# A change to a kernel

A Trainium2 kernel in Tile for eight cores. Each change is traced through the code before it is run; then its result is given, and at the end why.

## The inputs

From the reference program:

~~~python
D_MODEL = 2048
BATCH = 1
SEQ = 256
DEPTH = 1
N_META = 16
HEAD_DIM = 64
MIX_WIDTH = D_MODEL
RWKV_WIDTH = MIX_WIDTH // 2
SB_WIDTH = MIX_WIDTH - RWKV_WIDTH
RWKV_HEADS = RWKV_WIDTH // HEAD_DIM
SB_HEADS = SB_WIDTH // HEAD_DIM
DECAY_LORA = 64
ICLR_LORA = 64
GATE_LORA = 160
RWKV_COLS = 3 * RWKV_WIDTH + DECAY_LORA + ICLR_LORA + GATE_LORA
SB_COLS = 3 * SB_WIDTH
IN_COLS = RWKV_COLS + SB_COLS
D_FF = ((8 * D_MODEL // 3 + 255) // 256) * 256
CONV_WIDTH = 3
SB_BLOCK = 128
DEEPNORM_ALPHA = (2.0 * DEPTH) ** 0.25
DEEPNORM_BETA = (8.0 * DEPTH) ** -0.25
LN_EPS = 1e-5
GN_EPS = 64e-5
RMS_EPS = 1e-6
kernel_name = "hymba_rwkv7_stickbreak_deepnorm_convffn"
_first_inputs = setup_float32
_narrow_inputs = setup_float32
~~~

## The kernel

This version passes the check below. Parts that the changes do not touch are left out, as marked.

~~~python
import math
import ml_dtypes
import numpy as np
import concourse.bass as bass
import concourse.tile as tile
from concourse import mybir
AF = mybir.ActivationFunctionType
OP = mybir.AluOpType
BF = mybir.dt.bfloat16
F32 = mybir.dt.float32
GR = [list(range(8))]
T = 272
T0 = 14
N1 = T - T0
ALPHA = 2.0 ** 0.25
LAM = math.exp(-0.5)
CH = [(0, 96), (96, 192), (192, 272)]
D_FF = 5632
FF = 704
def input_shard_spec():
    A = ("core_a", "core_b", "hbm")
    return {
        "rwkv_w0": (None, A), "rwkv_a0": (None, A), "rwkv_k_k": (None, A), "rwkv_k_a": (None, A),
        "rwkv_gn_g": (None, A), "rwkv_gn_b": (None, A), "sb_norm_g": (None, A),
        "rwkv_w2": (None, None, A), "rwkv_a2": (None, None, A), "rwkv_g2": (None, None, A),
        "rwkv_r_k": (None, A, None), "w_out": (None, None, A),
        "ffn_conv_w": (None, None, A), "ffn_conv_b": (None, A), "ffn_w_down": (None, A, None),
    }
class _Consts:
    def __init__(self):
        self.cols, self.off, self.n = [], {}, 0
    def add(self, name, a):
        b = np.zeros((128, a.shape[1]), np.float32)
        b[: a.shape[0]] = a
        self.off[name] = (self.n, a.shape[1])
        self.cols.append(b)
        self.n += a.shape[1]
    def table(self):
        return np.concatenate(self.cols, axis=1)
# ... lines 40 to 68 left out
def kernel(tc, ins, outs):
    _kernel(tc, ins, outs)
def _kernel(tc, ins, outs, dbg=None):
    nc = tc.nc
    V, S, G, P = nc.vector, nc.scalar, nc.gpsimd, nc.tensor
# ... lines 74 to 77 left out
    with tc.sbuf_pool(name="sb", bufs=1) as pool, tc.psum_pool(name="ps", bufs=1) as pp, tc.manual_schedule():
        def sb(name, shape, dt=BF, tag=None, bufs=None):
            if tag is None:
                return pool.tile(shape, dt, name=name)
            return pool.tile(shape, dt, name=name, tag=tag, bufs=bufs)
        def ps(shape=(128, 512), dt=F32, tag="ps"):
            return pp.tile(list(shape), dt, name=tag, tag=tag, bufs={"ps": 4, "pz": 2, "pj": 2}[tag])
        def dump(name, ap):
            if dbg is not None and name in dbg:
                nc.sync.dma_start(out=dbg[name][:], in_=ap)
        pid = nc.sync.partition_id()
# ... lines 89 to 95 left out
        rA, rB, rC, rD = sb("rA", [32, 128]), sb("rB", [32, 128]), sb("rC", [64, 128]), sb("rD", [32, 128])
# ... lines 97 to 99 left out
        CF = sb("cf", [128, cf.n], F32)
# ... lines 101 to 105 left out
        W = {}
        Wall = sb("Wall", [128, 6, 16, 128], tag="big", bufs=1)
        CB = sb("cb", [128, cb.n])
        def loadw(n, o):
            W[n] = Wall[:, len(W)]
            nc.sync.dma_start(out=W[n], in_=w_in[:, bass.ds(pid * 128 + o, 128)].rearrange("(k p) n -> p k n", p=128))
        C = lambda n: CB[0:96 if n[0] in "ml" else 128, cb.off[n][0]: cb.off[n][0] + cb.off[n][1]]
        Cf = lambda n: CF[:, cf.off[n][0]: cf.off[n][0] + cf.off[n][1]]
        idt = sb("idt", [128, 128])
        ident = idt[:]
        G.memset(ident, 1.0)
        G.affine_select(ident, ident, [[1, 128]], OP.is_equal, 0.0, base=0, channel_multiplier=-1)
# ... lines 118 to 128 left out
        G.dma_start(out=rB[0:3, :], in_=mu[0, 0:3072].rearrange("(k c) -> k c", c=1024)[:, bass.ds(pidg * 128, 128)])
        G.dma_start(out=rB[3:5, :], in_=mu[0, 3072:3328].rearrange("(k p) -> k p", p=128))
        for r, n in ((5, "rwkv_w0"), (6, "rwkv_a0"), (7, "rwkv_k_k"), (8, "rwkv_k_a")):
            G.dma_start(out=rB[r:r + 1, :], in_=ins[n][0:1, :])
        G.dma_start(out=rB[9:10, 0:32], in_=mu[0:1, 3328:3360])
        G.dma_start(out=w2a2[0:64, :], in_=ins["rwkv_w2"][0])
        G.dma_start(out=w2a2[64:128, :], in_=ins["rwkv_a2"][0])
# ... lines 136 to 142 left out
        loadw("sv", 5408)
        nc.sync.dma_start(out=rD[0:1, :], in_=ins["rwkv_r_k"][0:1, :, :].rearrange("a h d -> a (h d)"))
        for r, n in ((1, "rwkv_gn_g"), (2, "rwkv_gn_b"), (3, "sb_norm_g")):
            nc.sync.dma_start(out=rD[r:r + 1, :], in_=ins[n][0:1, :])
        g2 = sb("g2", [128, 2, 128])
        nc.sync.dma_start(out=g2[:, 0, :], in_=ins["rwkv_g2"][0, 0:128, :])
        nc.sync.dma_start(out=g2[0:32, 1, :], in_=ins["rwkv_g2"][0, 128:160, :])
        wo = sb("wo", [128, 16, 256])
        nc.sync.dma_start(out=wo[:], in_=ins["w_out"][0].rearrange("(k p) n -> p k n", p=128))
        nc.sync.dma_start(out=rC[0:16, :], in_=ins["ln1_g"][0, :].rearrange("(k p) -> k p", p=128))
        nc.sync.dma_start(out=rC[16:32, :], in_=ins["ln1_b"][0, :].rearrange("(k p) -> k p", p=128))
        for i in range(3):
            nc.sync.dma_start(out=rC[32 + 6 * i: 37 + 6 * i, :], in_=ins["ffn_conv_w"][0, i, 0:640].rearrange("(k p) -> k p", p=128))
            nc.sync.dma_start(out=rC[37 + 6 * i: 38 + 6 * i, 0:64], in_=ins["ffn_conv_w"][0, i:i + 1, 640:704])
        nc.sync.dma_start(out=rC[50:55, :], in_=ins["ffn_conv_b"][0, 0:640].rearrange("(k p) -> k p", p=128))
        nc.sync.dma_start(out=rC[55:56, 0:64], in_=ins["ffn_conv_b"][0:1, 640:704])
        nc.sync.dma_start(out=rC[56:58, :], in_=ins["ln1_g"][0, bass.ds(pid * 256, 256)].rearrange("(k p) -> k p", p=128))
        wu = sb("wu", [128, 16, 1408])
        w_up = ins["ffn_w_up"][0]
        nc.sync.dma_start(out=wu[:, :, 0:704], in_=w_up[:, bass.ds(pid * FF, FF)].rearrange("(k p) n -> p k n", p=128))
        nc.sync.dma_start(out=wu[:, :, 768:1408], in_=w_up[:, bass.ds(pid * FF + D_FF, 640)].rearrange("(k p) n -> p k n", p=128))
        nc.sync.dma_start(out=wu[:, :, 704:768], in_=w_up[:, bass.ds(pid * FF + D_FF + 640, 64)].rearrange("(k p) n -> p k n", p=128))
        st = sb("st", [128, 9, 6], F32)
        mv = sb("mv", [128, 3, 2], F32)
        rstd = sb("rstd", [128, 3], F32)
        nmr = sb("nmr", [128, 3], F32)
        def rs_nm(i):
            S.activation(rstd[:, i:i + 1], mv[:, i, 1:2], AF.Ln, bias=eps[:, 0:1])
            S.activation(rstd[:, i:i + 1], rstd[:, i:i + 1], AF.Exp, scale=-0.5)
        def nrm(i, *aps):
            V.scalar_tensor_tensor(nmr[:, i:i + 1], mv[:, i, 0:1], -1.0, rstd[:, i:i + 1], OP.mult, OP.mult)
            for ap in aps:
                V.tensor_scalar(ap, ap, rstd[:, i:i + 1], nmr[:, i:i + 1], OP.mult, OP.add)
        hTf = sb("hT", [128, 16, T + 2], tag="hT", bufs=1)
        hT = hTf[:, :, 2:T + 2]
        TP = 288
        cs = sb("cs", [128, 3, 97], F32)
        sg = sb("sg", [128, TP], F32)
        km, rm = sb("km", [128, TP], F32), sb("rm", [128, TP], F32)
        rn, aa = sb("rn", [128, TP], F32, "q1", 1), sb("aa", [128, TP], F32)
        vm = sb("vm", [128, TP])
        for t_ in (sg, km, rm, rn, aa, vm):
            G.memset(t_[:, T:TP], 0.0)
        V.memset(cs[:, :, 0:1], 0.0)
        wm = ps(tag="pj")
# ... lines 188 to 206 left out
        mp = ps(tag="pj")
        P.matmul(mp[:, 0:2], lhsT=Cf("avg8"), rhs=me[:], start=True, stop=True)
        rp = ps([128, 1024], BF, "pz")
# ... lines 210 to 218 left out
        KT = ((0, 3), (3, 6), (6, 9), (9, 13), (13, 16))
        pts = []
        for i, (k0, k1) in enumerate(KT):
            pt = ps([128, 4, 256], BF, "ps" if i < 4 else "pj")
# ... lines 223 to 225 left out
        wm = ps(tag="pz")
# ... lines 227 to 241 left out
        pm = ps([128, 1024], BF, "pz")
# ... lines 243 to 261 left out
        rp2 = ps([128, 1024], BF, "pj")
# ... lines 263 to 269 left out
        colD = sb("colD", [128, 32], F32)
        colC = sb("colC", [128, 64], F32)
        def allgather(dst, src, pat="R p f -> S p R f"):
            with tc.collective(replica_groups=GR, shared_outs=[dst], sems=1) as cc:
                (r,) = cc.sems
                inc = cc.remote_dma_broadcast_einops(dst, src, remote_sem=r, repeat=pat)
                cc.wait_inc(r, inc, acquire=[dst])
        def proj(a, w, lo, n, ks=range(16)):
            for k in ks:
                P.matmul(a[0:n, 0:T], lhsT=w[:, k, lo:lo + n], rhs=hT[:, k, :], start=k == 0, stop=k == 15)
            return a
        def mixa(t, a, i, n, eng):
            if eng == "act":
                S.activation(t[0:n, 0:T], a[0:n, 0:T], AF.Identity, scale=omm[0:n, i:i + 1])
            else:
                V.tensor_scalar(t[0:n, 0:T], a[0:n, 0:T], omm[0:n, i:i + 1], None, OP.mult)
        def mixb(t, a, i, n, o=None):
            o = t if o is None else o
            m = colB[0:n, i:i + 1] if i < 5 else colD[0:n, 4:5]
            V.scalar_tensor_tensor(o[0:n, 1:T], a[0:n, 0:T - 1], m, t[0:n, 1:T], OP.mult, OP.add)
# ... lines 290 to 294 left out
        VK = (0, 128, 144)
        def projs():
            for n, dst in (("sq", qT), ("sk", kT)):
                a = ps(tag="pj")
# ... lines 299 to 304 left out
                a = ps(tag="pj")
# ... lines 306 to 311 left out
            a = ps(tag="pj")
# ... lines 313 to 316 left out
        def attn():
            HD = (slice(0, 64), slice(64, 128))
            z, e, s0, A0 = [], [], [], []
            W1 = T + 160
            def scores(d, st):
                a = ps(tag="pz")
                P.matmul(a[:, 0:T], lhsT=kT[d, 0:128], rhs=qT[d, :], start=True, stop=False)
                P.matmul(a[:, T:T + 144], lhsT=kT[d, 128:256], rhs=qT[d, 128:T], start=False, stop=False)
                P.matmul(a[:, T + 144:W1], lhsT=kT[d, 144:272], rhs=qT[d, 256:T], start=False, stop=st)
                return a
            def mask(t):
                for o in (0, T):
                    G.affine_select(t[:, o:o + 128], t[:, o:o + 128], [[1, 128]], OP.is_gt, 0.0, base=0, channel_multiplier=-1)
                l = t[:, T + 144:W1]
                G.affine_select(l, l, [[1, 16]], OP.is_gt, 0.0, base=112, channel_multiplier=-1)
                G.affine_select(l, l, [[0, 16]], OP.is_ge, 0.0, base=-112, channel_multiplier=1)
# ... lines 333 to 338 left out
            def relu(h):
                S.activation(e[h][:], z[h][:, 0:W1], AF.Relu, scale=-1.0, bias=eps[:, 4:5])
            def smax(h):
                V.tensor_tensor(s0[h][:], z[h][:, 0:W1], e[h][:], OP.max)
                mask(s0[h])
# ... lines 344 to 359 left out
            Z = []
# ... lines 361 to 373 left out
            po = ps(tag="pz")
# ... lines 375 to 383 left out
            pv = ps(tag="pj")
# ... lines 385 to 393 left out
        sproj, sattn = projs(), attn()
        def pump(which="ab"):
            if "a" in which:
                next(sproj, None)
            if "b" in which:
                next(sattn, None)
# ... lines 400 to 405 left out
        pg = ps(tag="pj")
        lo_ = sb("lo", [128, 2, 34], F32)
        lgo = sb("lgo", [128, 2, 34])
        G.memset(lgo[:, 1, :], 0.0)
        GN = ((128, 128), (256, 32))
# ... lines 411 to 422 left out
        px = ps(tag="pz")
        P.matmul(px[:, 0:T], lhsT=w2a2[0:64, :], rhs=la[0:64, :], start=True, stop=True)
        S.activation(sg[:, 0:T], px[:, 0:T], AF.Sigmoid, bias=colB[:, 5:6])
        pa = ps(tag="pz")
# ... lines 427 to 438 left out
        ar = proj(ps(), W["r"], 0, 128, range(13))
        pk = ps(tag="pz")
        P.matmul(pk[:, 0:T], lhsT=C("blk"), rhs=ksq[:], start=True, stop=True)
        proj(ar, W["r"], 0, 128, range(13, 16))
        E = sb("E", [128, 3, 97], F32)
# ... lines 444 to 447 left out
        t1 = sb("t1", [128, TP], F32)
        G.tensor_scalar(t1[:], aa[:], colB[:, 8:9], omm[:, 6:7], OP.mult, OP.add)
        kp = sb("kp", [128, TP], F32)
        G.tensor_tensor(kp[:], km[:], t1[:], OP.mult)
        S.activation(rn[:, 0:T], rn[:, 0:T], AF.Ln)
        S.activation(rn[:, 0:T], rn[:, 0:T], AF.Exp, scale=-0.5, bias=eps[:, 3:4])
        mixa(rm, ar, 0, 128, "act")
        r3 = lambda ap: ap.rearrange("p (c t) -> p c t", c=3)
        G.tensor_tensor(r3(aa[:]), r3(aa[:]), Ei[:], OP.mult)
        kE, kA = sb("kE", [128, TP], F32), sb("kA", [128, TP], F32)
        KR = sb("KR", [128, 2, TP])
        BK = sb("BK", [128, 2, TP])
        V.scalar_tensor_tensor(r3(kE[:]), r3(km[:]), colB[:, 7:8], E[:, :, 0:96], OP.mult, OP.mult)
        V.scalar_tensor_tensor(kA[:], km[:], colB[:, 7:8], aa[:], OP.mult, OP.mult)
        V.tensor_tensor(KR[:, 0, :], kE[:], rn[:], OP.mult)
        V.tensor_tensor(BK[:, 0, :], kA[:], rn[:], OP.mult)
        G.tensor_tensor(r3(BK[:, 1, :]), r3(kp[:]), Ei[:], OP.mult)
        LG = sb("LG", [128, 8, 2, 34])
        allgather(LG[:].rearrange("p r a t -> p r (a t)"), lgo[:].rearrange("p a t -> p (a t)"))
        av_ = proj(ps(), W["v"], 0, 128)
        vm32 = sb("vm32", [128, T], F32)
        mixa(vm32, av_, 2, 128, "act")
        rk = sb("rk", [128, T])
        rkw = sb("rkw", [128, 128])
        NH = 96
        CS = [(0, 96), (96, 192), (192, 288)]
        GA, XN, XT, NI, TK, RH = [], [], [], [], [], []
        NX, XT0, PQ = [], [], []
        def g1mm(c, tag):
            a, b = CS[c]
            NX.append(sb("nx%d" % c, [96, 2, 2, 96]))
            XT0.append(sb("xt%d" % c, [96, 2, 96]))
            PQ.append([])
            for h in range(2):
                d = slice(64 * h, 64 * h + 64)
                pq = ps(tag=tag)
                P.matmul(pq[0:96, 0:96], lhsT=BK[d, 0, a:b], rhs=KR[d, 0, a:b], start=True, stop=True)
                P.matmul(pq[0:96, 96:192], lhsT=KR[d, 0, a:b], rhs=BK[d, 0, a:b], start=True, stop=True)
                PQ[c].append(pq)
        def g1mask(c):
            nx = NX[c]
            for h in range(2):
                V.tensor_tensor(nx[:, h].rearrange("p s t -> p (s t)"), PQ[c][h][0:96, 0:192], C("m2"), OP.mult)
            nf = nx[:].rearrange("p h s t -> p (h s) t")
            if c == 0:
                V.tensor_tensor(nf, nf, C("id4")[0:96].rearrange("p (s t) -> p s t", s=4), OP.add)
            else:
                G.affine_select(nf, nf, [[0, 4], [1, 96]], OP.not_equal, 1.0, base=0, channel_multiplier=-1)
            NI.append(nx[:, :, 0, :]); XN.append(nx[:, :, 1, :]); XT.append(XT0[c][:])
        def g1xt(c):
            V.tensor_tensor(XT0[c][:], NX[c][:, :, 0, :], C("lv1t").unsqueeze(1).broadcast_to([96, 2, 96]), OP.mult)
        g1mm(0, "pz")
        g1mm(1, "ps")
        g1mask(0)
        for i in range(4):
            pump("a")
        g1xt(0)
        g1mask(1)
        mixb(rm, ar, 0, 128)
        mixb(vm32, av_, 2, 128, vm)
        G.tensor_copy(vm[:, 0:1], vm32[:, 0:1])
        g1mm(2, "ps")
        g1mask(2)
        pd = ps([128, 1024], BF, "pz")
        P.transpose(pd[:, 0:32], rD[:], ident[0:32, 0:32])
        S.copy(colD[:], pd[:, 0:32])
        pump("a")
        pump("a")
        g1xt(1)
        def gram2(c):
            a, b = CS[c]
            ga = sb("ga%d" % c, [96, 2, 3, 96])
            for h in range(2):
                d = slice(64 * h, 64 * h + 64)
                pq = ps()
                P.matmul(pq[0:96, 0:96], lhsT=BK[d, 0, a:b], rhs=KR[d, 1, a:b], start=True, stop=True)
                P.matmul(pq[0:96, 96:288], lhsT=BK[d, 1, a:b], rhs=KR[d, :, a:b], start=True, stop=True)
                V.tensor_tensor(ga[:, h].rearrange("p s t -> p (s t)"), pq[0:96, 0:288], C("m3"), OP.mult)
            GA.append(ga)
        def rhv(c):
            pq = ps()
            for h in range(2):
                d = slice(64 * h, 64 * h + 64)
                P.matmul(pq[0:96, d], lhsT=GA[c][:, h, 1, :], rhs=TK[c][:, 0, d], start=True, stop=True)
            rh = sb("rh%d" % c, [96, 128])
            S.copy(rh[:], pq[0:96, 0:128])
            RH.append(rh)
        def toks(c):
            a, b = CS[c]
            pt = ps()
            nt = 4 if c else 3
            for i, (x, w) in enumerate(((vm[:], C("cen")), (BK[:, 0, :], ident), (BK[:, 1, :], ident), (KR[:, 0, :], ident))[:nt]):
                P.matmul(pt[0:96, 128 * i:128 * i + 128], lhsT=x[:, a:b], rhs=w, start=True, stop=True)
            tk = sb("tk%d" % c, [96, nt, 128])
            S.copy(tk[:].rearrange("p a b -> p (a b)"), pt[0:96, 0:128 * nt])
            TK.append(tk)
        for li, m in enumerate((2, 4, 8, 16, 32, 64)):
            PB = []
            for c in range(3):
                pq = ps()
                for h in range(2):
                    P.matmul(pq[0:96, h * 96:h * 96 + 96], lhsT=NI[c][:, h, :], rhs=XN[c][:, h, :], start=True, stop=True)
                pbt = sb("pb%d_%d" % (m, c), [96, 2, 96], BF, "pb%d" % c, 2)
                V.tensor_tensor(pbt[:], pq[0:96, 0:192].rearrange("p (h t) -> p h t", h=2), C("lv%d" % m).unsqueeze(1).broadcast_to([96, 2, 96]), OP.mult)
                PB.append(pbt)
                if li == 0 and c == 1:
                    g1xt(2)
            if li == 0:
                V.tensor_tensor(r3(KR[:, 1, :]), r3(rm[:]), E[:, :, 1:97], OP.mult)
                G.tensor_tensor(rk[:], rm[:, 0:T], kp[:, 0:T], OP.mult)
                G.tensor_scalar(rkw[:], C("blk"), colD[:, 0:1], None, OP.mult)
            pump("a")
            if li == 0:
                pump("a")
            if li >= 1 and li != 4:
                pump("b")
            if li >= 3:
                pump("b")
            if li >= 3:
                rhv(li - 3)
            for c in range(3):
                pbt = PB[c]
                pr = ps()
                ev = V.tensor_copy if c == 1 and li < 2 else S.copy
                if m < 64:
                    for h in range(2):
                        P.matmul(pr[0:96, h * 192:h * 192 + 96], lhsT=XT[c][:, h, :], rhs=pbt[:, h, :], start=True, stop=True)
                        P.matmul(pr[0:96, h * 192 + 96:h * 192 + 192], lhsT=pbt[:, h, :], rhs=XT[c][:, h, :], start=True, stop=True)
                    xn_ = sb("x%d_%d" % (m, c), [96, 2, 2, 96], BF, "xl%d" % c, 2)
                    ev(xn_[:].rearrange("p h z t -> p (h z t)"), pr[0:96, 0:384])
                    XN[c], XT[c] = xn_[:, :, 0, :], xn_[:, :, 1, :]
                else:
                    for h in range(2):
                        P.matmul(pr[0:96, h * 96:h * 96 + 96], lhsT=pbt[:, h, :], rhs=XT[c][:, h, :], start=True, stop=True)
                    xn_ = sb("x%d_%d" % (m, c), [96, 2, 96])
                    (S.copy if c != 1 else V.tensor_copy)(xn_[:].rearrange("p h t -> p (h t)"), pr[0:96, 0:192])
                    XT[c] = xn_[:]
            if li < 3:
                toks(li)
            if 2 <= li < 5:
                gram2(li - 2)
            pump("b")
        py = ps(tag="pz")
        bon = sb("bon", [128, T], F32)
        ysq = sb("ysq", [128, T])
        grs = sb("grs", [128, T], F32, "q2", 1)
        gt = sb("gt", [128, T], F32, "q3", 1)
        HS = (slice(0, 64), slice(64, 128))
        def outs_(c, u, S_):
            a, b = CS[c]
            for h, d in enumerate(HS):
                P.matmul(py[d, a:b], lhsT=TK[c][:, 0, d], rhs=GA[c][:, h, 2, :], start=True, stop=False)
                P.matmul(py[d, a:b], lhsT=u[:, d], rhs=GA[c][:, h, 0, :], start=False, stop=c == 0)
            if c:
                P.matmul(py[:, a:b], lhsT=S_[:], rhs=KR[:, 1, a:b], start=False, stop=True)
        def bonus():
            pb = ps(tag="pj")
            P.matmul(pb[:, 0:T], lhsT=rkw[:], rhs=rk[:], start=True, stop=True)
            V.tensor_tensor(bon[:], pb[:, 0:T], vm[:, 0:T], OP.mult)
            G.tensor_scalar(bon[:], bon[:], colD[:, 2:3], None, OP.add)
            G.tensor_tensor(bon[:], bon[:], gg[:], OP.mult)
        def gnorm(a, b):
            S.activation(ysq[:, a:b], py[:, a:b], AF.Square)
            V.scalar_tensor_tensor(gt[:, a:b], py[:, a:b], colD[:, 1:2], gg[:, a:b], OP.mult, OP.mult)
            yield
            pv = ps(tag="pj")
            P.matmul(pv[:, 0:b - a], lhsT=C("blk64"), rhs=ysq[:, a:b], start=True, stop=True)
            S.activation(grs[:, a:b], pv[:, 0:b - a], AF.Ln, bias=eps[:, 1:2])
            S.activation(grs[:, a:b], grs[:, a:b], AF.Exp, scale=-0.5)
            yield
            lo = max(a, T0)
            V.tensor_tensor(gt[:, lo:b], gt[:, lo:b], grs[:, lo:b], OP.mult)
            V.tensor_tensor(yrw[:, lo - T0:b - T0], gt[:, lo:b], bon[:, lo:b], OP.add)
        def wmat(c):
            pw = ps()
            for h, d in enumerate(HS):
                P.matmul(pw[d, 0:96], lhsT=TK[c][:, 3, d], rhs=XT[c][:, h, :], start=True, stop=True)
            wt = sb("wt%d" % c, [128, 96])
            S.copy(wt[:], pw[:, 0:96])
            return wt
        def upre(c):
            pu = ps()
            for h, d in enumerate(HS):
                P.matmul(pu[0:96, d], lhsT=XT[c][:, h, :], rhs=RH[c][:, d], start=h == 0, stop=c == 0 and h == 1)
            return pu
        def ufin(c, pu):
            u = sb("u%d" % c, [96, 128])
            V.tensor_scalar(u[:], pu[0:96, 0:128], -1.0, None, OP.mult)
            return u
        def spre(c, S_):
            pS = ps()
            P.matmul(pS[:, 0:128], lhsT=TK[c][:, 2, :], rhs=TK[c][:, 0, :], start=True, stop=False)
            if S_ is not None:
                P.matmul(pS[:, 0:128], lhsT=ident, rhs=S_[:], start=False, stop=False)
            return pS
        def sfin(c, pS, u):
            P.matmul(pS[:, 0:128], lhsT=TK[c][:, 1, :], rhs=u[:], start=False, stop=True)
            s2 = sb("S%d" % c, [128, 128])
            V.scalar_tensor_tensor(s2[:], pS[:, 0:128], E[:, c, 96:97], C("blk"), OP.mult, OP.mult)
            return s2
        pu0 = upre(0)
        u0 = ufin(0, pu0)
        pS0 = spre(0, None)
        w1 = wmat(1)
        pu1 = upre(1)
        S0 = sfin(0, pS0, u0)
        w2 = wmat(2)
        pump("a")
        pump("a")
        pump("b")
        P.matmul(pu1[0:96, 0:128], lhsT=w1[:], rhs=S0[:], start=False, stop=True)
        u1 = ufin(1, pu1)
        bonus()
        pu2 = upre(2)
        pS1 = spre(1, S0)
        pump("b")
        outs_(0, u0, None)
        S1 = sfin(1, pS1, u1)
        pump("b")
        outs_(1, u1, S0)
        gnA = gnorm(0, 192)
        next(gnA)
        pump("b")
        P.matmul(pu2[0:96, 0:128], lhsT=w2[:], rhs=S1[:], start=False, stop=True)
        u2 = ufin(2, pu2)
        pump("b")
        next(gnA)
        pump("b")
        outs_(2, u2, S1)
        gnB = gnorm(192, T)
        next(gnB)
        next(gnA, None)
        next(gnB)
        next(gnB, None)
        for _ in range(40):
            pump("ab")
        wm = ps(tag="pj")
        for i in range(9):
            P.matmul(wm[:], lhsT=ident, rhs=hTf[:].rearrange("p k t -> p (k t)")[:, 0:512], start=True, stop=True)
        dump("yrw", yrw[:])
        ES = sb("ES", [128, 2, 8, N1], tag="es", bufs=1)
        esb, erw = ES[:, 0], ES[:, 1]
        NA = 192 - T0
        def gather(pairs):
            with tc.collective(replica_groups=GR, shared_outs=[d for d, _, _ in pairs], sems=len(pairs)) as cc:
                incs = [cc.remote_dma_broadcast_einops(d, x, remote_sem=r, repeat=pat) for r, (d, x, pat) in zip(cc.sems, pairs)]
                for r, i, (d, _, _) in zip(cc.sems, incs, pairs):
                    cc.wait_inc(r, i, acquire=[d])
        PAT = "R p f -> S p R f"
        gather([(esb, ysb[:], PAT), (erw[:, :, 0:NA], yrw[:, 0:NA], PAT), (erw[:, :, NA:N1], yrw[:, NA:N1], PAT)])
        pc_ = ps([128, 1024], BF, "pj")
        P.transpose(pc_[:, 0:64], rC[:], ident[0:64, 0:64])
        V.tensor_copy(colC[:], pc_[:, 0:64])
        U = sb("U", [128, 8, 2, N1 + 2], tag="wl", bufs=1)
        G.tensor_copy(U[:, :, :, N1:N1 + 1], colC[:, 0:16].rearrange("p (r m) -> p r m", m=2).unsqueeze(3))
        G.tensor_copy(U[:, :, :, N1 + 1:N1 + 2], colC[:, 16:32].rearrange("p (r m) -> p r m", m=2).unsqueeze(3))
        ub, uq, ug = sb("ub", [128, 2, N1]), sb("uq", [128, 2, N1]), sb("ug", [128, 2, N1])
        hown = sb("hown", [128, 2, N1])
        V.tensor_copy(hown[:], hTf[:, bass.ds(pidv * 2, 2), T0 + 2:T + 2])
        onesb = sb("onesb", [128, 128])
        V.memset(onesb[:], 1.0)
        wa = [ps(), ps()]
        for m in range(2):
            for k in range(8, 16):
                P.matmul(wa[m][:, 0:N1], lhsT=wo[:, k, 128 * m:128 * m + 128], rhs=esb[:, k - 8, :], start=k == 8, stop=False)
        for m in range(2):
            for k in range(8):
                P.matmul(wa[m][:, 0:NA], lhsT=wo[:, k, 128 * m:128 * m + 128], rhs=erw[:, k, 0:NA], start=False, stop=False)
        for m in range(2):
            for k in range(8):
                P.matmul(wa[m][:, NA:N1], lhsT=wo[:, k, 128 * m:128 * m + 128], rhs=erw[:, k, NA:N1], start=False, stop=k == 7)
            V.scalar_tensor_tensor(ub[:, m, :], hown[:, m, :], ALPHA, wa[m][:, 0:N1], OP.mult, OP.add)
            V.tensor_scalar(ug[:, m, :], ub[:, m, :], colC[:, 56 + m:57 + m], None, OP.mult)
            S.activation(uq[:, m, :], ub[:, m, :], AF.Square)
        strow = sb("strow", [1, 2, 2 * N1])
        for i, t in enumerate((ub, uq)):
            a = ps()
            for m in range(2):
                P.matmul(a[0:1, 0:N1], lhsT=onesb[:, 0:1], rhs=t[:, m, :], start=m == 0, stop=m == 1)
            S.copy(strow[:, 0, i * N1:(i + 1) * N1], a[0:1, 0:N1])
            V.tensor_tensor(strow[:, 1, i * N1:(i + 1) * N1], a[0:1, 0:N1], strow[:, 0, i * N1:(i + 1) * N1], OP.subtract)
        S8 = sb("S8", [8, 4 * N1])
        gather([(U[:, :, 0, 0:N1], ug[:, 0, :], PAT), (U[:, :, 1, 0:N1], ug[:, 1, :], PAT), (S8[:], strow[:].rearrange("p a f -> p (a f)"), "R p f -> S (R p) f")])
        wd = sb("wd", [128, 6, 2048], tag="big", bufs=1)
        G.memset(wd[0:1, 0, 0:1], 0.0)
        nc.sync.dma_start(out=wd[:, 0:5, :], in_=ins["ffn_w_down"][0, 0:640, :].rearrange("(k p) n -> p k n", p=128))
        nc.sync.dma_start(out=wd[0:64, 5, :], in_=ins["ffn_w_down"][0, 640:704, :])
        bc = {}
        for n in ("ln1_g", "ln1_b", "ln2_g", "ln2_b"):
            bc[n] = sb("bc_" + n, [128, 512])
            for g in range(4):
                nc.sync.dma_start(out=bc[n][32 * g:32 * g + 32, :], in_=ins[n][0:1, 512 * g:512 * g + 512].broadcast_to([32, 512]))
        S8v = S8[:].rearrange("p (a i f) -> p a i f", a=2, i=2)
        mean, rs1, mr1 = sb("mean", [128, T], F32, "q5", 1)[:, 0:N1], sb("rs1", [128, T], F32, "q6", 1)[:, 0:N1], sb("mr1", [128, T], F32, "q7", 1)[:, 0:N1]
        def stats1():
            p1, p2 = ps(tag="pj"), ps(tag="pj")
            for i, p_ in enumerate((p1, p2)):
                for z in range(2):
                    P.matmul(p_[:, 0:N1], lhsT=onesb[0:8, :], rhs=S8v[:, z, i, :], start=z == 0, stop=z == 1)
            S.mul(mean[:], p1[:, 0:N1], 1.0 / 2048)
            S.activation(mr1[:], mean[:], AF.Square)
            V.scalar_tensor_tensor(rs1[:], p2[:, 0:N1], 1.0 / 2048, mr1[:], OP.mult, OP.subtract)
            V.tensor_scalar(rs1[:], rs1[:], 0.0, 1e-5, OP.max, OP.add)
            S.activation(rs1[:], rs1[:], AF.Ln)
            S.activation(rs1[:], rs1[:], AF.Exp, scale=-0.5)
            S.preload_act_table_set("silu_and_others")
            V.tensor_tensor(mr1[:], mean[:], rs1[:], OP.mult)
# ... lines 755 to 757 left out
        def own():
            G.tensor_copy(uo[:], U[:].rearrange("p r m f -> p (r m) f")[:, :, bass.ds(pidg * 32 + 2, 32)])
            for g in range(4):
                G.tensor_copy(ro[:, 0, g, :], rs1[0:1, bass.ds(pidg * 32 + 2, 32)])
                G.tensor_copy(ro[:, 1, g, :], mr1[0:1, bass.ds(pidg * 32 + 2, 32)])
        def residual():
            pr = ps(tag="pz")
            for z in range(2):
                P.matmul(pr[:, z:z + 1], lhsT=ro[:, z].rearrange("p g t -> p (g t)"), rhs=Cf("ones")[0:1, 0:1], start=True, stop=True)
            rsc = sb("rsc", [128, 2], F32)
            V.tensor_copy(rsc[:, 0:1], pr[:, 0:1])
            V.tensor_scalar(rsc[:, 1:2], pr[:, 1:2], -ALPHA, None, OP.mult)
            pr = ps(tag="pz")
            for g in range(4):
                for j in range(4):
                    P.matmul(pr[32 * g:32 * g + 32, 128 * j:128 * j + 128], lhsT=uo[:, 4 * g + j, :], rhs=ident, start=True, stop=True)
            V.tensor_scalar(res[:], pr[:], rsc[:, 0:1], ALPHA, OP.mult, OP.mult)
            V.scalar_tensor_tensor(res[:], bc["ln1_g"][:], rsc[:, 1:2], res[:], OP.mult, OP.add)
            V.scalar_tensor_tensor(res[:], bc["ln1_b"][:], ALPHA, res[:], OP.mult, OP.add)
            dump("res", res[:])
        wsum = sb("wsum", [128, 6], F32)
        V.tensor_tensor(wsum[:], colC[:, 32:38], colC[:, 38:44], OP.add)
        V.tensor_tensor(wsum[:], wsum[:], colC[:, 44:50], OP.add)
        ncw = sb("ncw", [128, 18], F32)
        V.tensor_scalar(ncw[:], colC[:, 32:50], -1.0, None, OP.mult)
        cw = lambda i, t, n: ncw[0:n, 6 * i + t: 6 * i + t + 1]
        act = sb("act", [128, 6, 256])
        Uk = U[:].rearrange("p r m f -> p (r m) f")
        rot = ["ps", "pz", "ps", "pj"] * 4
        def up(lo):
            a = ps(tag=rot.pop(0))
            for k in list(range(0, 16, 2)) + list(range(1, 16, 2)):
                P.matmul(a[:, 0:N1 + 2], lhsT=wu[:, k, lo:lo + 128], rhs=Uk[:, k, :], start=k == 0, stop=k == 15)
            return a
        TS = (5, 0, 1, 2, 3, 4)
        acc = {5: (up(640),) * 2}
        stats1()
        acc[0] = (up(0), up(768))
        pend = None
        def finish(t, n, vt_, sl_, pv_, vo):
            V.scalar_tensor_tensor(act[0:n, t, :], vt_, pv_[vo, N1 + 1:N1 + 2], sl_, OP.subtract, OP.mult)
        for t in TS:
            n = 64 if t == 5 else 128
            if t < 4:
                acc[t + 1] = (up(128 * t + 128), up(896 + 128 * t))
            pg_, pv_ = acc[t]
            gt_ = sb("gt%d" % t, [128, N1], F32, "fgt", 2)
            V.tensor_tensor(gt_[:], pg_[:, 0:N1], rs1[:], OP.mult)
            V.scalar_tensor_tensor(gt_[:], mr1[:], pg_[:, N1:N1 + 1], gt_[:], OP.mult, OP.subtract)
            sv_ = sb("sv%d" % t, [128, 256], F32, "fsv", 2)
            S.activation(sv_[0:n], gt_[0:n, 0:256], AF.Copy, scale=cw(0, t, n))
            cb_ = sb("cb%d" % t, [128, 1], F32)
            V.scalar_tensor_tensor(cb_[0:n], pg_[0:n, N1 + 1:N1 + 2], wsum[0:n, t:t + 1], colC[0:n, 50 + t:51 + t], OP.mult, OP.add)
            sl_ = sb("sl%d" % t, [128, 256], F32, "fsl", 2)
            if t == 5:
                vo, va, sa = slice(64, 128), gt_[64:128, 2:N1], sl_[64:128]
            else:
                vt_ = sb("vt%d" % t, [128, 256], F32, "fvt", 2)
                V.tensor_tensor(vt_[:], pv_[:, 2:N1], rs1[:, 2:N1], OP.mult)
# ... lines 817 to 826 left out
        own()
        av = act[:].rearrange("p k (m t) -> p k t m", t=2)
        wv = wd[:].rearrange("p k (g j c) -> p k j g c", g=4, j=4)
        ss = sb("ss", [128, 512], F32)
        st2 = sb("st2", [128, 4, 6], F32)
        sel = C("sel").rearrange("p (t m) -> p t m", t=2)
        PA = sb("PA", [128, 4, 2, 512], tag="hT", bufs=1)
        RE = sb("RE", [128, 4, 2, 512], tag="es", bufs=1)
        KD = (5, 0, 1, 2, 3, 4)
        dn = {}
        def down(j, t, ks):
            if (j, t) not in dn:
                dn[j, t] = ps()
            for k in ks:
                n = 64 if k == 5 else 128
                P.matmul(dn[j, t][:], lhsT=av[0:n, k, t], rhs=wv[0:n, k, j], start=k == 5, stop=k == 4)
        def fold(j):
            rd = ps(tag="pz")
            for g in range(4):
                for t in range(2):
                    P.matmul(rd[32 * g:32 * g + 32, 0:128], lhsT=sel[:, t, :], rhs=RE[:, j, t, 128 * g:128 * g + 128], start=t == 0, stop=t == 1)
            V.tensor_tensor(ss[:, 128 * j:128 * j + 128], rd[:, 0:128], res[:, 128 * j:128 * j + 128], OP.add)
            V.bn_stats(st2[:, j, :], ss[:, 128 * j:128 * j + 128])
        for t in range(2):
            down(0, t, KD[:5])
        for j in range(4):
            for t in range(2):
                down(j, t, KD[5:] if j == 0 else KD)
                (V.tensor_copy if t else S.copy)(PA[:, j, t, :], dn[j, t][:])
            if j == 0:
                residual()
        S.preload_act_table_set("natural_log_exp_and_others")
        with tc.collective(replica_groups=GR, shared_outs=[RE[:, j] for j in range(4)], sems=4) as cc:
            incs = [cc.remote_dma_broadcast_einops(RE[:, j], PA[:, j], remote_sem=cc.sems[j], rearrange="R (S i) t c -> S (R i) t c", sizes={"S": 8, "i": 16}) for j in range(4)]
            for j in range(4):
                cc.wait_inc(cc.sems[j], incs[j], acquire=[RE[:, j]])
        for j in range(4):
            fold(j)
# ... lines 865 to 876 left out
        FIN = sb("fin", [128, 2, 8, 256], tag="xf", bufs=1)
# ... lines 878 to 883 left out
        with tc.collective(replica_groups=GR, shared_outs=fin, sems=2) as cc:
            incs = [cc.remote_dma_broadcast_einops(fin[i], yo[i][:], remote_sem=cc.sems[i], repeat=PAT) for i in range(2)]
            for i in range(2):
                cc.wait_inc(cc.sems[i], incs[i], acquire=[fin[i]])
        ov = out[0].rearrange("(r t) (g h c) -> h g t r c", r=8, g=4, h=2)
        for h in range(2):
# ... lines 890 to 892 left out
~~~

## The check

Each version is built for the chip and then run in the instruction-level simulator with its race detector on. The run must end, and the outputs must be finite and agree with the reference within bounds. A version can fail by a data race, a semaphore race, a deadlock, NaN or inf, wrong values, a read of memory that it has not written, or a refusal by the build. The simulator fills memory that was never written with NaN and refuses most reads of bytes that still belong to an earlier tile. Tile gives a tile its slot at its first write; tiles of one tag take their slots in the order in which the code first writes them, while other ready work may be reordered; a deadlock over slots is found when the kernel is built.

## Change 1, to the kernel above

~~~diff
--- before.py
+++ after.py
@@ -160,8 +160,7 @@
         wu = sb("wu", [128, 16, 1408])
         w_up = ins["ffn_w_up"][0]
         nc.sync.dma_start(out=wu[:, :, 0:704], in_=w_up[:, bass.ds(pid * FF, FF)].rearrange("(k p) n -> p k n", p=128))
-        nc.sync.dma_start(out=wu[:, :, 768:1408], in_=w_up[:, bass.ds(pid * FF + D_FF, 640)].rearrange("(k p) n -> p k n", p=128))
-        nc.sync.dma_start(out=wu[:, :, 704:768], in_=w_up[:, bass.ds(pid * FF + D_FF + 640, 64)].rearrange("(k p) n -> p k n", p=128))
+        nc.sync.dma_start(out=wu[:, :, 704:960], in_=w_up[:, bass.ds(pid * FF + D_FF, 256)].rearrange("(k p) n -> p k n", p=128))
         st = sb("st", [128, 9, 6], F32)
         mv = sb("mv", [128, 3, 2], F32)
         rstd = sb("rstd", [128, 3], F32)
@@ -463,7 +462,9 @@
         V.tensor_tensor(BK[:, 0, :], kA[:], rn[:], OP.mult)
         G.tensor_tensor(r3(BK[:, 1, :]), r3(kp[:]), Ei[:], OP.mult)
         LG = sb("LG", [128, 8, 2, 34])
-        allgather(LG[:].rearrange("p r a t -> p r (a t)"), lgo[:].rearrange("p a t -> p (a t)"))
+        LGf = LG[:].rearrange("p r a t -> p r (a t)")
+        gate_cc = tc.collective(replica_groups=GR, shared_outs=[LGf], sems=1)
+        gcc = gate_cc.__enter__()
         av_ = proj(ps(), W["v"], 0, 128)
         vm32 = sb("vm32", [128, T], F32)
         mixa(vm32, av_, 2, 128, "act")
@@ -496,24 +497,51 @@
             NI.append(nx[:, :, 0, :]); XN.append(nx[:, :, 1, :]); XT.append(XT0[c][:])
         def g1xt(c):
             V.tensor_tensor(XT0[c][:], NX[c][:, :, 0, :], C("lv1t").unsqueeze(1).broadcast_to([96, 2, 96]), OP.mult)
+        def toks(c):
+            a, b = CS[c]
+            nt = 3 if c else 2
+            pt = ps(tag="pj")
+            for i, x in enumerate((BK[:, 0, :], BK[:, 1, :], KR[:, 0, :])[:nt]):
+                P.matmul(pt[0:96, 128 * i:128 * i + 128], lhsT=x[:, a:b], rhs=ident, start=True, stop=True)
+            tk = sb("tk%d" % c, [96, nt, 128])
+            S.copy(tk[:].rearrange("p a b -> p (a b)"), pt[0:96, 0:128 * nt])
+            TK.append(tk)
+        TV = sb("tv", [96, 3, 128])
+        def toksv():
+            pt = ps(tag="pj")
+            for c, (a, b) in enumerate(CS):
+                P.matmul(pt[0:96, 128 * c:128 * c + 128], lhsT=vm[:, a:b], rhs=C("cen"), start=True, stop=True)
+            S.copy(TV[:].rearrange("p a b -> p (a b)"), pt[0:96, 0:384])
+        PB = {}
+        def pqm(c, m):
+            pq = ps()
+            for h in range(2):
+                P.matmul(pq[0:96, h * 96:h * 96 + 96], lhsT=NI[c][:, h, :], rhs=XN[c][:, h, :], start=True, stop=True)
+            pbt = sb("pb%d_%d" % (m, c), [96, 2, 96], BF, "pb%d" % c, 2)
+            V.tensor_tensor(pbt[:], pq[0:96, 0:192].rearrange("p (h t) -> p h t", h=2), C("lv%d" % m).unsqueeze(1).broadcast_to([96, 2, 96]), OP.mult)
+            PB[c] = pbt
+        mixb(rm, ar, 0, 128)
         g1mm(0, "pz")
         g1mm(1, "ps")
         g1mask(0)
-        for i in range(4):
-            pump("a")
+        toks(0)
+        pump("a")
+        pump("a")
+        g1mm(2, "pz")
         g1xt(0)
         g1mask(1)
-        mixb(rm, ar, 0, 128)
+        g1mask(2)
+        pqm(0, 2)
+        pump("a")
+        pump("a")
+        toks(1)
+        g1xt(1)
+        pqm(1, 2)
+        toks(2)
+        g1xt(2)
+        pqm(2, 2)
         mixb(vm32, av_, 2, 128, vm)
         G.tensor_copy(vm[:, 0:1], vm32[:, 0:1])
-        g1mm(2, "ps")
-        g1mask(2)
-        pd = ps([128, 1024], BF, "pz")
-        P.transpose(pd[:, 0:32], rD[:], ident[0:32, 0:32])
-        S.copy(colD[:], pd[:, 0:32])
-        pump("a")
-        pump("a")
-        g1xt(1)
         def gram2(c):
             a, b = CS[c]
             ga = sb("ga%d" % c, [96, 2, 3, 96])
@@ -528,47 +556,32 @@
             pq = ps()
             for h in range(2):
                 d = slice(64 * h, 64 * h + 64)
-                P.matmul(pq[0:96, d], lhsT=GA[c][:, h, 1, :], rhs=TK[c][:, 0, d], start=True, stop=True)
+                P.matmul(pq[0:96, d], lhsT=GA[c][:, h, 1, :], rhs=TV[:, c, d], start=True, stop=True)
             rh = sb("rh%d" % c, [96, 128])
             S.copy(rh[:], pq[0:96, 0:128])
             RH.append(rh)
-        def toks(c):
-            a, b = CS[c]
-            pt = ps()
-            nt = 4 if c else 3
-            for i, (x, w) in enumerate(((vm[:], C("cen")), (BK[:, 0, :], ident), (BK[:, 1, :], ident), (KR[:, 0, :], ident))[:nt]):
-                P.matmul(pt[0:96, 128 * i:128 * i + 128], lhsT=x[:, a:b], rhs=w, start=True, stop=True)
-            tk = sb("tk%d" % c, [96, nt, 128])
-            S.copy(tk[:].rearrange("p a b -> p (a b)"), pt[0:96, 0:128 * nt])
-            TK.append(tk)
+        SLOT = {0: ("a", "a"), 1: ("aa", "b"), 2: ("ab", "ab"), 3: ("ab", "ab"), 4: ("abb", "b"), 5: ("ab", "ab")}
+        def slot(li, i):
+            for w in SLOT[li][i]:
+                pump(w)
         for li, m in enumerate((2, 4, 8, 16, 32, 64)):
-            PB = []
-            for c in range(3):
-                pq = ps()
-                for h in range(2):
-                    P.matmul(pq[0:96, h * 96:h * 96 + 96], lhsT=NI[c][:, h, :], rhs=XN[c][:, h, :], start=True, stop=True)
-                pbt = sb("pb%d_%d" % (m, c), [96, 2, 96], BF, "pb%d" % c, 2)
-                V.tensor_tensor(pbt[:], pq[0:96, 0:192].rearrange("p (h t) -> p h t", h=2), C("lv%d" % m).unsqueeze(1).broadcast_to([96, 2, 96]), OP.mult)
-                PB.append(pbt)
-                if li == 0 and c == 1:
-                    g1xt(2)
-            if li == 0:
+            if li:
+                for c in range(3):
+                    pqm(c, m)
+            if li == 1:
                 V.tensor_tensor(r3(KR[:, 1, :]), r3(rm[:]), E[:, :, 1:97], OP.mult)
                 G.tensor_tensor(rk[:], rm[:, 0:T], kp[:, 0:T], OP.mult)
+                pd = ps([128, 1024], BF, "pz")
+                P.transpose(pd[:, 0:32], rD[:], ident[0:32, 0:32])
+                S.copy(colD[:], pd[:, 0:32])
                 G.tensor_scalar(rkw[:], C("blk"), colD[:, 0:1], None, OP.mult)
-            pump("a")
-            if li == 0:
-                pump("a")
-            if li >= 1 and li != 4:
-                pump("b")
-            if li >= 3:
-                pump("b")
+            slot(li, 0)
             if li >= 3:
                 rhv(li - 3)
             for c in range(3):
                 pbt = PB[c]
                 pr = ps()
-                ev = V.tensor_copy if c == 1 and li < 2 else S.copy
+                ev = V.tensor_copy if c == 1 and li in (1, 2) else S.copy
                 if m < 64:
                     for h in range(2):
                         P.matmul(pr[0:96, h * 192:h * 192 + 96], lhsT=XT[c][:, h, :], rhs=pbt[:, h, :], start=True, stop=True)
@@ -582,11 +595,14 @@
                     xn_ = sb("x%d_%d" % (m, c), [96, 2, 96])
                     (S.copy if c != 1 else V.tensor_copy)(xn_[:].rearrange("p h t -> p (h t)"), pr[0:96, 0:192])
                     XT[c] = xn_[:]
-            if li < 3:
-                toks(li)
+            if li == 1:
+                toksv()
+                inc = gcc.remote_dma_broadcast_einops(LGf, lgo[:].rearrange("p a t -> p (a t)"), remote_sem=gcc.sems[0], repeat="R p f -> S p R f")
+                gcc.wait_inc(gcc.sems[0], inc, acquire=[LGf])
+                gate_cc.__exit__(None, None, None)
             if 2 <= li < 5:
                 gram2(li - 2)
-            pump("b")
+            slot(li, 1)
         py = ps(tag="pz")
         bon = sb("bon", [128, T], F32)
         ysq = sb("ysq", [128, T])
@@ -596,7 +612,7 @@
         def outs_(c, u, S_):
             a, b = CS[c]
             for h, d in enumerate(HS):
-                P.matmul(py[d, a:b], lhsT=TK[c][:, 0, d], rhs=GA[c][:, h, 2, :], start=True, stop=False)
+                P.matmul(py[d, a:b], lhsT=TV[:, c, d], rhs=GA[c][:, h, 2, :], start=True, stop=False)
                 P.matmul(py[d, a:b], lhsT=u[:, d], rhs=GA[c][:, h, 0, :], start=False, stop=c == 0)
             if c:
                 P.matmul(py[:, a:b], lhsT=S_[:], rhs=KR[:, 1, a:b], start=False, stop=True)
@@ -621,7 +637,7 @@
         def wmat(c):
             pw = ps()
             for h, d in enumerate(HS):
-                P.matmul(pw[d, 0:96], lhsT=TK[c][:, 3, d], rhs=XT[c][:, h, :], start=True, stop=True)
+                P.matmul(pw[d, 0:96], lhsT=TK[c][:, 2, d], rhs=XT[c][:, h, :], start=True, stop=True)
             wt = sb("wt%d" % c, [128, 96])
             S.copy(wt[:], pw[:, 0:96])
             return wt
@@ -636,12 +652,12 @@
             return u
         def spre(c, S_):
             pS = ps()
-            P.matmul(pS[:, 0:128], lhsT=TK[c][:, 2, :], rhs=TK[c][:, 0, :], start=True, stop=False)
+            P.matmul(pS[:, 0:128], lhsT=TK[c][:, 1, :], rhs=TV[:, c, :], start=True, stop=False)
             if S_ is not None:
                 P.matmul(pS[:, 0:128], lhsT=ident, rhs=S_[:], start=False, stop=False)
             return pS
         def sfin(c, pS, u):
-            P.matmul(pS[:, 0:128], lhsT=TK[c][:, 1, :], rhs=u[:], start=False, stop=True)
+            P.matmul(pS[:, 0:128], lhsT=TK[c][:, 0, :], rhs=u[:], start=False, stop=True)
             s2 = sb("S%d" % c, [128, 128])
             V.scalar_tensor_tensor(s2[:], pS[:, 0:128], E[:, c, 96:97], C("blk"), OP.mult, OP.mult)
             return s2
@@ -652,37 +668,35 @@
         pu1 = upre(1)
         S0 = sfin(0, pS0, u0)
         w2 = wmat(2)
-        pump("a")
-        pump("a")
         pump("b")
+        bonus()
         P.matmul(pu1[0:96, 0:128], lhsT=w1[:], rhs=S0[:], start=False, stop=True)
         u1 = ufin(1, pu1)
-        bonus()
         pu2 = upre(2)
         pS1 = spre(1, S0)
+        S1 = sfin(1, pS1, u1)
         pump("b")
         outs_(0, u0, None)
-        S1 = sfin(1, pS1, u1)
+        outs_(1, u1, S0)
         pump("b")
-        outs_(1, u1, S0)
+        P.matmul(pu2[0:96, 0:128], lhsT=w2[:], rhs=S1[:], start=False, stop=True)
+        u2 = ufin(2, pu2)
         gnA = gnorm(0, 192)
         next(gnA)
         pump("b")
-        P.matmul(pu2[0:96, 0:128], lhsT=w2[:], rhs=S1[:], start=False, stop=True)
-        u2 = ufin(2, pu2)
-        pump("b")
+        outs_(2, u2, S1)
         next(gnA)
         pump("b")
-        outs_(2, u2, S1)
         gnB = gnorm(192, T)
         next(gnB)
         next(gnA, None)
+        pump("b")
         next(gnB)
         next(gnB, None)
         for _ in range(40):
             pump("ab")
         wm = ps(tag="pj")
-        for i in range(9):
+        for i in range(6):
             P.matmul(wm[:], lhsT=ident, rhs=hTf[:].rearrange("p k t -> p (k t)")[:, 0:512], start=True, stop=True)
         dump("yrw", yrw[:])
         ES = sb("ES", [128, 2, 8, N1], tag="es", bufs=1)
@@ -704,6 +718,9 @@
         ub, uq, ug = sb("ub", [128, 2, N1]), sb("uq", [128, 2, N1]), sb("ug", [128, 2, N1])
         hown = sb("hown", [128, 2, N1])
         V.tensor_copy(hown[:], hTf[:, bass.ds(pidv * 2, 2), T0 + 2:T + 2])
+        hg = sb("hg", [128, 2, N1])
+        for m in range(2):
+            G.tensor_scalar(hg[:, m, :], hown[:, m, :], colC[:, 56 + m:57 + m], ALPHA, OP.mult, OP.mult)
         onesb = sb("onesb", [128, 128])
         V.memset(onesb[:], 1.0)
         wa = [ps(), ps()]
@@ -716,8 +733,8 @@
         for m in range(2):
             for k in range(8):
                 P.matmul(wa[m][:, NA:N1], lhsT=wo[:, k, 128 * m:128 * m + 128], rhs=erw[:, k, NA:N1], start=False, stop=k == 7)
+            V.scalar_tensor_tensor(ug[:, m, :], wa[m][:, 0:N1], colC[:, 56 + m:57 + m], hg[:, m, :], OP.mult, OP.add)
             V.scalar_tensor_tensor(ub[:, m, :], hown[:, m, :], ALPHA, wa[m][:, 0:N1], OP.mult, OP.add)
-            V.tensor_scalar(ug[:, m, :], ub[:, m, :], colC[:, 56 + m:57 + m], None, OP.mult)
             S.activation(uq[:, m, :], ub[:, m, :], AF.Square)
         strow = sb("strow", [1, 2, 2 * N1])
         for i, t in enumerate((ub, uq)):
@@ -726,8 +743,13 @@
                 P.matmul(a[0:1, 0:N1], lhsT=onesb[:, 0:1], rhs=t[:, m, :], start=m == 0, stop=m == 1)
             S.copy(strow[:, 0, i * N1:(i + 1) * N1], a[0:1, 0:N1])
             V.tensor_tensor(strow[:, 1, i * N1:(i + 1) * N1], a[0:1, 0:N1], strow[:, 0, i * N1:(i + 1) * N1], OP.subtract)
+        wm = ps()
+        for i in range(5):
+            P.matmul(wm[:], lhsT=ident, rhs=hTf[:].rearrange("p k t -> p (k t)")[:, 0:512], start=True, stop=True)
         S8 = sb("S8", [8, 4 * N1])
         gather([(U[:, :, 0, 0:N1], ug[:, 0, :], PAT), (U[:, :, 1, 0:N1], ug[:, 1, :], PAT), (S8[:], strow[:].rearrange("p a f -> p (a f)"), "R p f -> S (R p) f")])
+        G.memset(wu[0:1, 0, 960:961], 0.0)
+        nc.sync.dma_start(out=wu[:, :, 960:1408], in_=w_up[:, bass.ds(pid * FF + D_FF + 256, 448)].rearrange("(k p) n -> p k n", p=128))
         wd = sb("wd", [128, 6, 2048], tag="big", bufs=1)
         G.memset(wd[0:1, 0, 0:1], 0.0)
         nc.sync.dma_start(out=wd[:, 0:5, :], in_=ins["ffn_w_down"][0, 0:640, :].rearrange("(k p) n -> p k n", p=128))
@@ -784,22 +806,29 @@
         act = sb("act", [128, 6, 256])
         Uk = U[:].rearrange("p r m f -> p (r m) f")
         rot = ["ps", "pz", "ps", "pj"] * 4
-        def up(lo):
-            a = ps(tag=rot.pop(0))
-            for k in list(range(0, 16, 2)) + list(range(1, 16, 2)):
-                P.matmul(a[:, 0:N1 + 2], lhsT=wu[:, k, lo:lo + 128], rhs=Uk[:, k, :], start=k == 0, stop=k == 15)
+        wu2 = wu[:].rearrange("p k (a n) -> p k a n", a=2)
+        def up(t, v, a=None, o=(0, 1)):
+            a = ps(tag=rot.pop(0)) if a is None else a
+            for p_ in o:
+                for k in range(p_, 16, 2):
+                    w = wu2[:, k, :, 640:704] if t == 5 else wu2[:, k, v, 128 * t:128 * t + 128]
+                    P.matmul(a[:, 0:N1 + 2], lhsT=w, rhs=Uk[:, k, :], start=k == 0, stop=k == 15)
             return a
-        TS = (5, 0, 1, 2, 3, 4)
-        acc = {5: (up(640),) * 2}
+        TS = (0, 1, 2, 3, 4, 5)
+        e0, e1_ = up(0, 0, o=(0,)), up(0, 1, o=(0,))
+        up(0, 0, e0, (1,))
         stats1()
-        acc[0] = (up(0), up(768))
+        up(0, 1, e1_, (1,))
+        acc = {0: (e0, e1_)}
         pend = None
         def finish(t, n, vt_, sl_, pv_, vo):
             V.scalar_tensor_tensor(act[0:n, t, :], vt_, pv_[vo, N1 + 1:N1 + 2], sl_, OP.subtract, OP.mult)
         for t in TS:
             n = 64 if t == 5 else 128
             if t < 4:
-                acc[t + 1] = (up(128 * t + 128), up(896 + 128 * t))
+                acc[t + 1] = (up(t + 1, 0), up(t + 1, 1))
+            elif t == 4:
+                acc[5] = (up(5, 0),) * 2
             pg_, pv_ = acc[t]
             gt_ = sb("gt%d" % t, [128, N1], F32, "fgt", 2)
             V.tensor_tensor(gt_[:], pg_[:, 0:N1], rs1[:], OP.mult)
@@ -832,14 +861,14 @@
         sel = C("sel").rearrange("p (t m) -> p t m", t=2)
         PA = sb("PA", [128, 4, 2, 512], tag="hT", bufs=1)
         RE = sb("RE", [128, 4, 2, 512], tag="es", bufs=1)
-        KD = (5, 0, 1, 2, 3, 4)
+        KD = (0, 1, 2, 3, 4, 5)
         dn = {}
         def down(j, t, ks):
             if (j, t) not in dn:
                 dn[j, t] = ps()
             for k in ks:
                 n = 64 if k == 5 else 128
-                P.matmul(dn[j, t][:], lhsT=av[0:n, k, t], rhs=wv[0:n, k, j], start=k == 5, stop=k == 4)
+                P.matmul(dn[j, t][:], lhsT=av[0:n, k, t], rhs=wv[0:n, k, j], start=k == 0, stop=k == 5)
         def fold(j):
             rd = ps(tag="pz")
             for g in range(4):
@@ -847,11 +876,12 @@
                     P.matmul(rd[32 * g:32 * g + 32, 0:128], lhsT=sel[:, t, :], rhs=RE[:, j, t, 128 * g:128 * g + 128], start=t == 0, stop=t == 1)
             V.tensor_tensor(ss[:, 128 * j:128 * j + 128], rd[:, 0:128], res[:, 128 * j:128 * j + 128], OP.add)
             V.bn_stats(st2[:, j, :], ss[:, 128 * j:128 * j + 128])
-        for t in range(2):
-            down(0, t, KD[:5])
+        for j in range(2):
+            for t in range(2):
+                down(j, t, KD[:4])
         for j in range(4):
             for t in range(2):
-                down(j, t, KD[5:] if j == 0 else KD)
+                down(j, t, KD[4:] if j < 2 else KD)
                 (V.tensor_copy if t else S.copy)(PA[:, j, t, :], dn[j, t][:])
             if j == 0:
                 residual()
~~~

### Trace

**Step 1. Hunks.**
- wu loads: gate columns 0:704, value 704:960 now; value 960:1408 later.
- allgather is split: the collective is entered early; remote DMA, wait and exit come after `li == 1`.
- toks drops `vm` and moves to tag "pj"; new TV [96,3,128], toksv, pqm, dict PB.
- mixb(rm), g1mm(2) (now "pz"), g1xt, the first pqm round and the pd transpose all move.
- Level loop: pumps from SLOT; `ev` on li 1 and 2; KR[:,1], rk, rkw at li 1.
- TK indices drop by one; TV replaces TK[:,0].
- Tail: bonus, S1, outs_, u2 and pumps reordered; fewer warm matmuls.
- hg is new; ug comes from PSUM and hg; five warm matmuls go on a "ps" tile.
- Late wu DMA after a memset.
- up(t, v, a, o), TS, acc, KD, down's start/stop and its prefetch change.

**Step 2. Does wu hold the right column when read?** Old layout: gate 0:704, last 64 values at 704:768, first 640 at 768:1408. New: 704:960 takes 256 columns from D_FF, and 960:1408 takes 448 from D_FF+256; 256+448 = 704, ending at 1408. `wu2 = ... (a n) -> p k a n", a=2` has n = 704. t=0 value: 704:832. t=1: 832:960, ending at the early load's edge. t=2: 960:1088, from the late DMA. t=5: `wu2[:, k, :, 640:704]` is 640:704 and 1344:1408, giving 64 gate then 64 value rows. That is the row order which `vo = slice(64, 128)` expects. Late DMA and memset overlap at element 960, so Tile orders them, and the readers after. Every byte has a writer.

**Step 3. Is that two-run stationary operand legal?** It is [128,2,64], with partitions from dim 0 and later dims as element steps, which is the form the Trainium skill's SBUF page gives for an operand. It has 128 columns, filling `a[:, 0:N1+2]`. The printed passing code has no multi-dim lhsT, only multi-dim rhs operands such as `KR[d, :, a:b]`. Builder acceptance remains a small risk.

**Step 4. Are TK and TV indices consistent?** toks order is BK0, BK1, KR0. sfin used 1 and now 0 (BK0); spre used 2 and now 1 (BK1); wmat used 3 and now 2 (KR0). c=0 has nt=2, indices 0 and 1; wmat runs only for c=1 and 2. TV is 3·128 = 384 columns, one bank. toksv runs at li 1, after mixb(vm32) and the copy of column 0; columns T:TP of vm are zeroed by the early memset. First TV reader is rhv(0) at li 3. TK shrinks by three 128-column blocks, 768 bytes, and TV adds 768; hg adds about 1 KiB. Closed.

**Step 5. Are moved values read after their writes?** `mixb(rm, ar...)` follows mixa(rm), so KR[:,1] at li 1 reads a finished rm; gram2(0) first reads KR[:,1] at li 2. colD is copied at li 1 before rkw, bonus and gnorm. Pumps 5 and 6 of "a" (li 0) now precede colD, where formerly only 1 to 4 did; the projs body is partly left out, but its visible role there is q/k projection. `g1xt(c)` precedes each li 0 use of XT[c]. pqm(c,2) follows g1mask(c). At li ≥ 1 the three pqm calls replace PB before its use; bufs=2 per pb tag is enough.

**Step 6. Could a pump read LG before the remote DMA?** Old "a" pumps before bonus: 4+2+2+5+2 = 15. New: 2+2, li 0: 2, li 1: 2, making 8 before the DMA; li 2: 2, li 3: 2, li 4: 1, li 5: 2, so 15 before bonus. gg is therefore emitted to the same point. Which pump reads LG is left out; the gate is the last tile of projs, after sq, sk and the VK part, so 8 of 15 is plausibly short of it. Also the old code starts attn, which needs qT and kT, after 8, which suggests that the first eight are q and k. Not fully closable.

The collective itself keeps `shared_outs=[LGf]`, one semaphore, the same DMA pattern and a wait with acquire, and exits afterwards. lgo has no printed rewrite in between. No other printed collective opens inside.

**Step 7. Does attn run ahead of projs?** "b" pumps before a9, a10, a11, a12, a13, a14, a15. Old: 1, 3, 5, 8, 10, 13, 13. New: 1, 2, 3, 4, 5, 8, 9. attn is never earlier relative to projs. Closed.

**Step 8. PSUM slots in the front part (ps 4, pz 2, pj 2).** ar and av_ hold two ps; g1mm(1) takes the others. pqm(0,2) needs a fifth: ar was freed by mixb(rm), earlier on VectorE. pqm(1,2) and pqm(2,2) use slots freed by g1mask(1). av_ is freed by mixb(vm32), which waits on no later matmul. pz: g1mm(0) freed by g1mask(0), then g1mm(2) freed by g1mask(2), then pd; first "b" comes later. pj: toks is short-lived, so even with one projection tile open the second slot serves. toks(1), toks(2) and toksv fall after 4 and 8 pumps.

**Step 9. Tail slots.** ps: pu0, pS0, pw1, pu1 fill four; pw2 takes pu0's after ufin(0); pu2 and pS1 take slots freed by S0 and wt1. pu1's final matmul needs S0, already issued. pz: py's first write, outs_(0), now comes after 12 "b" pumps (10+2) instead of 15 (13+2). If attn then held both pz tiles with a release only after a later pump, the queue could lock.

In py, each start clears bits of the half being written; finished columns keep data, and outs_(2) opens 192:288 after columns 0:192 are complete. Those groups never interleave.

**Step 10. hg and ug.** hg = hown·g·ALPHA on GpSimd, all in SBUF; colC is written before by `V.tensor_copy(colC...)` and hown by VectorE. ug = wa·g + hg equals g·(ALPHA·hown + wa). It has one PSUM tensor input, legal on VectorE. The five warm matmuls read the still-live hTf; PA takes that tag later.

**Step 11. FFN slots.** rot hands out: e0 ps, e1_ pz; acc1 ps, pj; acc2 ps, pz; acc3 ps, pj; acc4 ps, pz; acc5 ps. stats1 takes both pj and frees them before acc1 needs one, without needing a later matmul. e0 runs even k (start at 0) then odd (stop at 15); e1_ likewise in another bank. Middle trip t=2: acc[3] uses ps and pj; t=0's tiles are read by then. t=4 makes acc5, t=5 makes none. The pend handling is left out; finish takes its tile as arguments.

**Step 12. down.** Four ps tiles open with k = 0..3, start at 0; then 4 and 5, stop at 5. dn(1,1) may wait for acc5's readers, which need no later matmul. down(2,0) waits for PA's copy of dn(0,0), already issued. residual uses pz. wd and act have writers for the 64 rows of k=5.

**Step 13. Weighing.** No printed line yields a wrong index, an unwritten read or a closed wait cycle. The riskiest new access is the gate's read of LG behind the delayed collective; the 8-of-15 pump count and `gcc.wait_inc(..., acquire=[LGf])` close it as far as printed lines go. Second is py's earlier claim on pz, where a fault would be a deadlock. A pass is forecast.

Verdict before the run: it passes the check (chance of passing: 72 in 100).

### Result

The version was refused by the build.

~~~text
AssertionError: matmul: the stationary operand (lhsT) lowers to [[22528, 128], [704, 2], [1, 64]], which must be a [K, M] pattern with exactly one free dimension (got 3 dims including the partition dim); slice or rearrange lhsT so its free dims merge (the compiler back end: "RHS AP can only have one free dimension")
~~~

## Trying a fix

The message refuses a stationary operand with two free dims. Its partition step 22528 is 16·1408, the row of `wu`; `[704, 2], [1, 64]` is `wu2[:, k, :, 640:704]`, which `up(5, 0)` builds: 64 gate columns at 640 and 64 value columns at 1344. The gap of 704 cannot merge. Step 3 left this as a small risk. The change set it off by laying the values out in order from 704, where the old layout kept the last 64 at 704:768, beside the gate's last 64. A repair can give t = 5 one run of 128 columns with gate rows first. Restoring the old placement does so and keeps the early and late loads; two 64-column matmuls would double that tile's matmul count. The other printed lhsT operands have one free dim.

~~~diff
--- before.py
+++ after.py
@@ -161,5 +161,5 @@
         w_up = ins["ffn_w_up"][0]
         nc.sync.dma_start(out=wu[:, :, 0:704], in_=w_up[:, bass.ds(pid * FF, FF)].rearrange("(k p) n -> p k n", p=128))
-        nc.sync.dma_start(out=wu[:, :, 704:960], in_=w_up[:, bass.ds(pid * FF + D_FF, 256)].rearrange("(k p) n -> p k n", p=128))
+        nc.sync.dma_start(out=wu[:, :, 768:1024], in_=w_up[:, bass.ds(pid * FF + D_FF, 256)].rearrange("(k p) n -> p k n", p=128))
         st = sb("st", [128, 9, 6], F32)
         mv = sb("mv", [128, 3, 2], F32)
@@ -749,6 +749,7 @@
         S8 = sb("S8", [8, 4 * N1])
         gather([(U[:, :, 0, 0:N1], ug[:, 0, :], PAT), (U[:, :, 1, 0:N1], ug[:, 1, :], PAT), (S8[:], strow[:].rearrange("p a f -> p (a f)"), "R p f -> S (R p) f")])
-        G.memset(wu[0:1, 0, 960:961], 0.0)
-        nc.sync.dma_start(out=wu[:, :, 960:1408], in_=w_up[:, bass.ds(pid * FF + D_FF + 256, 448)].rearrange("(k p) n -> p k n", p=128))
+        G.memset(wu[0:1, 0, 1024:1025], 0.0)
+        nc.sync.dma_start(out=wu[:, :, 1024:1408], in_=w_up[:, bass.ds(pid * FF + D_FF + 256, 384)].rearrange("(k p) n -> p k n", p=128))
+        nc.sync.dma_start(out=wu[:, :, 704:768], in_=w_up[:, bass.ds(pid * FF + D_FF + 640, 64)].rearrange("(k p) n -> p k n", p=128))
         wd = sb("wd", [128, 6, 2048], tag="big", bufs=1)
         G.memset(wd[0:1, 0, 0:1], 0.0)
@@ -807,11 +808,10 @@
         Uk = U[:].rearrange("p r m f -> p (r m) f")
         rot = ["ps", "pz", "ps", "pj"] * 4
-        wu2 = wu[:].rearrange("p k (a n) -> p k a n", a=2)
         def up(t, v, a=None, o=(0, 1)):
             a = ps(tag=rot.pop(0)) if a is None else a
             for p_ in o:
                 for k in range(p_, 16, 2):
-                    w = wu2[:, k, :, 640:704] if t == 5 else wu2[:, k, v, 128 * t:128 * t + 128]
-                    P.matmul(a[:, 0:N1 + 2], lhsT=w, rhs=Uk[:, k, :], start=k == 0, stop=k == 15)
+                    lo = 640 if t == 5 else 768 * v + 128 * t
+                    P.matmul(a[:, 0:N1 + 2], lhsT=wu[:, k, lo:lo + 128], rhs=Uk[:, k, :], start=k == 0, stop=k == 15)
             return a
         TS = (0, 1, 2, 3, 4, 5)
~~~

Every lhsT in `up` is now a 128-column run: t = 5 reads 640:768, values of t = 0 to 4 start at 768, 896, 1024, 1152 and 1280. The loads cover 0:704, 768:1024, 1024:1408 and 704:768, so 1408 columns have writers and the space total stays. One more late DMA is the only addition. The delayed collective, the unprinted pumps and the slot order of the tail could still hide a race or deadlock; a pass is more likely. Chance of passing: 77 in 100.

The patched version passed the check.

The run confirms that this layout builds and that the whole patched version, which was not run on a chip, passes. It cures the fault. The early 256 and late 448 value columns keep their split; the late ones now take two DMAs, and of the change only the in-order placement of the value columns, with its `wu2` view, is taken back. No other printed lhsT needs mending. The delayed collective and the reordered tail passed along with everything else, not tested alone.

## Why change 1 failed

The rule comes from the build message: without `perf_mode=DoubleRow`, the stationary operand must be a [K, M] pattern with exactly one free dimension, so a slice with two free dims is then accepted only if they merge. Before the change `up(640)` took `wu[:, k, 640:768]`, one run of 128 columns, because the 64-column load at 704:768 stood beside the end of the gate.

On a chip. The build refuses this version, so no program exists and nothing reaches a chip.

The trace in hindsight. Step 3 went wrong. It saw the [128,2,64] operand and asked the right question, then rested on "the form the Trainium skill's SBUF page gives for an operand". A form that fits operands in general does not settle what a matmul's stationary slot accepts. The step also noted that the printed passing code has a multi-dim rhs but no multi-dim lhsT, and still left the matter as "a small risk".

The passing kernel held a hint: it split the value load into 640 and 64 columns, placed out of order, and `up(640)` read one run across the end of the gate and 704:768.

Step 2 checked the bytes correctly, but right bytes did not make a legal operand. Step 13 named the LG read and py's slot as the main risks and left this operand out; the patched version passed with both of those unchanged.

To carry over. When a weight layout changes, write out the [step, count] list of each matmul's lhsT slice, the odd-sized last tile included, and check that its free dimensions merge into one dimension; a legal multi-dimensional rhs does not show that the same pattern is legal as lhsT.
